# A change to a kernel

A Trainium2 kernel in Tile for eight cores. Each change is traced through the code before it is run; then its result is given, and at the end why.

## The inputs

From the reference program:

~~~python
D_MODEL = 1024
BATCH = 1
SEQ = 256
DEPTH = 2
EPS = 1e-6
GM_WIDTH = 512
GM_GROUPS = 4
GM_GROUP_DIM = GM_WIDTH // GM_GROUPS
GM_CHUNK = 128
SSM_INNER = 1024
SSM_HEAD_DIM = 64
SSM_HEADS = SSM_INNER // SSM_HEAD_DIM
SSM_GROUPS = 2
SSM_STATE = 128
SSM_CONV = 4
SSM_CONV_DIM = SSM_INNER + 2 * SSM_GROUPS * SSM_STATE
SSM_CHUNK = 128
DA_HEADS = 4
DA_HEAD_DIM = 64
DA_V_DIM = 2 * DA_HEAD_DIM
DA_QK_WIDTH = DA_HEADS * 2 * DA_HEAD_DIM
DA_WIDTH = DA_HEADS * DA_V_DIM
ROPE_DIM = DA_HEAD_DIM // 4
ROPE_THETA = 500000.0
Q_BLOCK = 128
N_BRANCH = 3
IN_SIZES = (GM_WIDTH, GM_WIDTH, SSM_INNER, SSM_CONV_DIM, SSM_HEADS, DA_QK_WIDTH, DA_QK_WIDTH, DA_WIDTH, N_BRANCH * D_MODEL)
IN_DIM = sum(IN_SIZES)
FFN_DIM = 2816
FFN_CONV = 3
kernel_name = 'hybrid_gmlp_ssd_diffattn_block'
~~~

The reference program's inputs, by name, type and shape, before any split over the cores:

~~~text
x: bfloat16 [1, 256, 1024]
attn_norm_g: bfloat16 [2, 1024]
w_in: bfloat16 [2, 1024, 8208]
gm_v_norm_g: bfloat16 [2, 512]
gm_w_s: bfloat16 [2, 4, 128, 128]
gm_b_s: bfloat16 [2, 4, 128]
ssm_conv_w: bfloat16 [2, 1536, 4]
ssm_conv_b: bfloat16 [2, 1536]
ssm_dt_bias: bfloat16 [2, 16]
ssm_a_log: bfloat16 [2, 16]
ssm_d: bfloat16 [2, 16]
ssm_norm_g: bfloat16 [2, 1024]
da_q_norm_g: bfloat16 [2, 64]
da_k_norm_g: bfloat16 [2, 64]
da_lambda: bfloat16 [2, 4, 64]
da_subln_g: bfloat16 [2, 128]
w_branch_a: bfloat16 [2, 512, 1024]
w_branch_b: bfloat16 [2, 1024, 1024]
w_branch_c: bfloat16 [2, 512, 1024]
w_out: bfloat16 [2, 1024, 1024]
ffn_norm_g: bfloat16 [2, 1024]
ffn_w_up: bfloat16 [2, 1024, 5632]
ffn_conv_w: bfloat16 [2, 5632, 3]
ffn_conv_b: bfloat16 [2, 5632]
ffn_w_down: bfloat16 [2, 2816, 1024]
~~~

## The kernel

This version passes the check below. Parts that the changes do not touch are left out, as marked.

~~~python
import contextlib
import math
import numpy as np
import ml_dtypes
import concourse.bass as bass
from concourse import mybir
AF = mybir.ActivationFunctionType
ALU = mybir.AluOpType
BF = mybir.dt.bfloat16
F32 = mybir.dt.float32
EPS = 1e-6
L = 2
GROUPS = [list(range(8))]
GC = 0.7978845608028654
def input_shard_spec():
    return {}
def _consts():
    U = np.triu(np.ones((128, 128), np.float32))
    ident = np.eye(128, dtype=np.float32)
    pos = np.arange(256, dtype=np.float32)
    inv = (1.0 / (500000.0 ** (np.arange(0, 16, 2, dtype=np.float32) / 16))).astype(np.float32)
    ang = pos[:, None] * inv[None, :]
# ... lines 23 to 29 left out
def kernel(tc, ins, outs):
    nc = tc.nc
    ins = {k: v[tuple(slice(None) for _ in v.shape)] for k, v in ins.items()}
    V, S, G, T = nc.vector, nc.scalar, nc.gpsimd, nc.tensor
    X = mybir.AxisListType.X
# ... lines 35 to 38 left out
    pid = nc.sync.partition_id()
    own = nc.tensor.partition_id() % 2
    with contextlib.ExitStack() as es:
# ... lines 42 to 45 left out
        def ps(shape, dt=F32):
            return pp.tile(shape, dt, name="p", tag="p")
        def sb(shape, dt, name, bufs=1):
            return wk.tile(shape, dt, name=name, tag=name, bufs=bufs)
        def P(shape, dt, name, tag=None):
            return pool.tile(shape, dt, name=name, tag=tag) if tag else pool.tile(shape, dt, name=name)
        def bcast(src):
            return src.partition_broadcast(128)
        sd = nc.sync.dma_start
# ... lines 55 to 60 left out
        ident, Ub, negL, ones = (cbt[:, 128 * i:128 * i + 128] for i in range(4))
# ... lines 62 to 70 left out
        def row(a, n, src, eng=None):
            (eng or nc.sync).dma_start(out=prw[0:1, a:a + n].rearrange("o (l c) -> o l c", l=L), in_=src.partition_broadcast(1))
# ... lines 73 to 75 left out
        cw = P([128, 3, L, 4], BF, "cw")
        brow = P([1, L, 3, 128], BF, "brow")
        gws = P([128, L, 128], BF, "gws")
        def win_tiles(l):
            return dict(wt=P([128, 8, 514], BF, f"wt{l}"),
                        wx=P([128, 8, 384], BF, f"wx{l}", "wx"), wz=P([128, 8, 128], BF, f"wz{l}", "wz"),
                        wg=P([128, 8, 384], BF, f"wg{l}", "wg"))
        def load_win(l, W, params):
            w = ins["w_in"][l].rearrange("(k p) c -> p k c", p=128)
            def d(o, off, n, pieces):
                st = 8 // pieces
                for i in range(pieces):
                    sd(out=o[:, st * i:st * i + st], in_=w[:, st * i:st * i + st, bass.ds(off, n)])
            big, small = (1, 1) if l == 0 else (4, 2)
            hd = (pid // 2) * 128
            wt, wx, wg = W["wt"], W["wx"], W["wg"]
            grp = pid // 4
            par = []
            if params:
                cbv = ins["ssm_conv_b"]
                offs = (pid * 128, grp * 128 + 1024, grp * 128 + 1280)
                par = [
                    lambda: sd(out=tabt[:, 64:96], in_=cf_d[:, bass.ds((pid % 2) * 32, 32)]),
                    lambda: row(1152, 4, ins["ssm_dt_bias"][:, bass.ds(pid * 2, 2)]),
                    lambda: row(1156, 4, ins["ssm_a_log"][:, bass.ds(pid * 2, 2)]),
                    lambda: sd(out=maskt, in_=mk_d[bass.ds((pid % 2) * 128, 128), :]),
                    lambda: sd(out=cw[:, 2], in_=ins["ssm_conv_w"][:, bass.ds(offs[2], 128), :].rearrange("l c k -> c l k")),
                    lambda: sd(out=brow[:, :, 2], in_=cbv[:, bass.ds(offs[2], 128)].partition_broadcast(1)),
                    lambda: sd(out=cw[:, 1], in_=ins["ssm_conv_w"][:, bass.ds(offs[1], 128), :].rearrange("l c k -> c l k")),
                    lambda: sd(out=brow[:, :, 1], in_=cbv[:, bass.ds(offs[1], 128)].partition_broadcast(1)),
                    lambda: sd(out=cw[:, 0], in_=ins["ssm_conv_w"][:, bass.ds(offs[0], 128), :].rearrange("l c k -> c l k")),
                    lambda: sd(out=brow[:, :, 0], in_=cbv[:, bass.ds(offs[0], 128)].partition_broadcast(1)),
                    lambda: sd(out=prw[0:1, 640:1152].rearrange("o (l v c) -> o l v c", l=L, v=4), in_=ins["da_lambda"].partition_broadcast(1)),
                    lambda: row(256, 128, ins["gm_v_norm_g"][:, bass.ds(pid * 64, 64)]),
                    lambda: row(384, 256, ins["da_subln_g"]),
                    lambda: row(1160, 4, ins["ssm_d"][:, bass.ds(pid * 2, 2)]),
                    lambda: sd(out=rows2[0:2, :], in_=ins["ssm_norm_g"][:, bass.ds(pid * 128, 128)]),
                    lambda: sd(out=rows2[2:4, :], in_=ins["gm_b_s"][:, bass.ds(pid // 2, 1), :].rearrange("l o t -> (l o) t")),
                    lambda: sd(out=gws[:], in_=ins["gm_w_s"][:, bass.ds(pid // 2, 1), :, :].rearrange("l o t s -> t (l o) s")),
                ]
            def p(n=1):
                for _ in range(n):
                    if par:
                        par.pop(0)()
            d(wt[:, :, 0:128], hd + 4112, 128, big)
            d(wt[:, :, 128:130], pid * 2 + 3584, 2, 1)
            p(1)
            d(wt[:, :, 130:258], hd + 3600, 128, big)
            p(2)
            d(wt[:, :, 258:386], hd + 4624, 128, big)
            d(wt[:, :, 386:450], pid * 64 + 512, 64, small)
            d(wt[:, :, 450:514], pid * 64, 64, small)
            p(1)
            d(wx[:, :, 256:384], grp * 128 + 3328, 128, big)
            p(2)
            d(wx[:, :, 128:256], grp * 128 + 3072, 128, big)
            p(2)
            d(wx[:, :, 0:128], pid * 128 + 2048, 128, big)
            p(9)
            d(W["wz"][:], pid * 128 + 1024, 128, big)
            for i in (0, 2, 1):
                d(wg[:, :, 128 * i:128 * i + 128], pid * 128 + (5136 + 1024 * i), 128, big)
        def load_branch(l):
            wa = P([128, 8, 128], BF, f"wa{l}")
            wc = P([128, 4, 128], BF, f"wc{l}")
            wb = P([128, 8, 128], BF, f"wb{l}")
            wo = P([128, 1024], BF, f"wo{l}")
            cs = bass.ds(pid * 128, 128)
            for i in range(2):
                k4 = slice(4 * i, 4 * i + 4)
                for hf in range(2):
                    sd(out=wa[64 * hf:64 * hf + 64, k4], in_=ins["w_branch_a"][l].rearrange("(k p) c -> p k c", p=64)[:, k4, cs])
            for i in range(2):
                k2 = slice(2 * i, 2 * i + 2)
                sd(out=wc[:, k2], in_=ins["w_branch_c"][l].rearrange("(k p) c -> p k c", p=128)[:, k2, cs])
            for i in range(4):
                k2 = slice(2 * i, 2 * i + 2)
                sd(out=wb[:, k2], in_=ins["w_branch_b"][l].rearrange("(k p) c -> p k c", p=128)[:, k2, cs])
            for i in range(2):
                sd(out=wo[:, 512 * i:512 * i + 512], in_=ins["w_out"][l, cs, 512 * i:512 * i + 512])
            return wa, wc, wb, wo
        def load_ffn(l):
            wup = P([128, 8, 2, 352], BF, f"wup{l}", "wup")
            wd = P([128, 3, 1024], BF, f"wd{l}", "wd")
            u = ins["ffn_w_up"][l].rearrange("(k p) c -> p k c", p=128)
            for q in range(4):
                for gv in range(2):
                    sd(out=wup[:, 2 * q:2 * q + 2, gv, :], in_=u[:, 2 * q:2 * q + 2, bass.ds(pid * 352 + gv * 2816, 352)])
            dn = ins["ffn_w_down"][l]
            for j in range(3):
                m = 128 if j < 2 else 96
                for i in range(2):
                    sd(out=wd[0:m, j, 512 * i:512 * i + 512], in_=dn[bass.ds(pid * 352 + 128 * j, m), 512 * i:512 * i + 512])
            return wup, wd
        win, br, ff = [None, None], [None, None], [None, None]
        win[0] = win_tiles(0)
        load_win(0, win[0], True)
        x32 = P([32, 1024], BF, "x32", "of")
        sd(out=x32[:], in_=x_in[0, bass.ds(pid * 32, 32), :])
        br[0] = load_branch(0)
# ... lines 176 to 178 left out
        fb = ins["ffn_conv_b"].rearrange("l (g c) -> l g c", g=2)
        def load_fconv(l):
            for gv in range(2):
                sd(out=fcw[:, l, gv, 0:2, :], in_=fw[l, gv, bass.ds(pid * 352, 256), :].rearrange("(j p) k -> p j k", p=128))
                sd(out=fcw[0:96, l, gv, 2, :], in_=fw[l, gv, bass.ds(pid * 352 + 256, 96), :])
                sd(out=fcb[:, l, gv, 0:2], in_=fb[l, gv, bass.ds(pid * 352, 256)].rearrange("(j p) -> p j", p=128))
                sd(out=fcb[0:96, l, gv, 2:3], in_=fb[l, gv, bass.ds(pid * 352 + 256, 96)].unsqueeze(1))
        gsc = P([1, 2], F32, "gsc")
        load_fconv(0)
        NS = 16
        hT = [P([128, 8, 256], BF, f"hT{l}") for l in range(L)]
# ... lines 190 to 203 left out
        bufs = [b] * L
# ... lines 205 to 207 left out
        shared += [outR[0][:], outR[1][:], xoR[:]]
        E = mybir.EngineType
        cc = es.enter_context(tc.collective(replica_groups=GROUPS, shared_outs=shared, sems=NS * L))
        es.enter_context(tc.manual_schedule(engines={E.PE, E.Activation, E.DVE, E.Pool}))
        def gather(dst, src, sem, pat="R P F -> S P R F"):
            inc = cc.remote_dma_broadcast_einops(dst, src, remote_sem=sem, repeat=pat)
            return lambda: cc.wait_inc(sem, inc, acquire=[dst])
        def a2a(dst, src, sem):
            inc = cc.remote_dma_broadcast_einops(dst, src, remote_sem=sem, rearrange="R P S F -> S P R F")
            return lambda: cc.wait_inc(sem, inc, acquire=[dst])
        epst = P([128, 1], F32, "epst")
        V.memset(epst[:], EPS)
        mhalf = P([128, 2], F32, "mhalf")
        V.memset(mhalf[:], -0.5)
        onesrow = P([1, 256], BF, "onesrow")
        V.memset(onesrow[:], 1.0)
# ... lines 224 to 231 left out
        def act_rsqrt(out, in_, n, shape, name):
            t = sb(shape, F32, "rl_" + name)
            S.activation(t[:], in_, AF.Ln, bias=epst[:, 0:1], scale=1.0 / n)
            S.activation(out, t[:], AF.Exp, scale=-0.5)
        def pool_rsqrt(out, ss, eps):
            G.tensor_scalar(out=ss[:], in0=ss[:], scalar1=eps, scalar2=None, op0=ALU.add)
            G.tensor_tensor(out=out[:], in0=ss[:], in1=mhalf[:, 0:ss.shape[1]], op=ALU.pow)
        def warm(n):
            if n == 0:
                return
            p = ps([128, 512])
            for _ in range(n):
                T.matmul(p[:], lhsT=ident, rhs=cbt[:, 0:512], start=True, stop=True)
# ... lines 245 to 253 left out
        rs0 = P([128, 2], F32, "rs0")
        junk = sb([128, 2, 1024], BF, "junk")
        S.activation(junk[:, 0, :], xt[:, 0, :], AF.Square, accum_out=ss0[:, 0:1])
        V.scalar_tensor_tensor(out=junk[:, 1, :], in0=xt[:, 1, :], scalar=1.0, in1=xt[:, 1, :], op0=ALU.mult, op1=ALU.mult, accum_out=ss0[:, 1:2])
        act_rsqrt(rs0[:], ss0[:], 1024, [128, 2], "x")
        warm(4)
        attn_g = cols[:, 0:16].rearrange("p (l k) -> p l k", l=L)
        ffn_g = cols[:, 16:32].rearrange("p (l k) -> p l k", l=L)
# ... lines 262 to 265 left out
        V.tensor_scalar(out=pbs[:, 0:128], in0=ppr[:, 0:128], scalar1=0.125, scalar2=None, op0=ALU.mult)
# ... lines 267 to 281 left out
        identf = P([128, 128], F32, "identf")
        def setup_rope(l):
            for u in range(3):
                qi = 0 if u == 2 else 1
                A = pbs[:].rearrange("p (q l d) -> p q l d", q=2, l=L)[:, qi, l]
                bA = lambda a, b: A[:, a:b].unsqueeze(1).to_broadcast([128, 2, b - a])
                bT = lambda t, n: t.unsqueeze(1).to_broadcast([128, 2, n])
                cos, sin = tab[:, u, 0, :], tab[:, u, 1, :]
                rA, rB = ropeA[:, l, u], ropeB[:, l, u]
                G.tensor_copy(rA[:, :, 16:64], bA(16, 64))
                G.tensor_tensor(out=rA[:, :, 0:16], in0=bA(0, 16), in1=bT(cos, 16), op=ALU.mult)
                G.tensor_tensor(out=rB[:, :, 0:8], in0=bA(8, 16), in1=bT(sin[:, 0:8], 8), op=ALU.mult)
                G.tensor_tensor(out=rB[:, :, 8:16], in0=bA(0, 8), in1=bT(sin[:, 8:16], 8), op=ALU.mult)
        setup_rope(0)
        cwf = P([128, 3, L, 4], F32, "cwf")
        browh = P([1, L, 3, 128], BF, "browh")
        dtbf = P([128, L, 2], F32, "dtbf")
        aneg = P([128, L, 2], F32, "aneg")
        vgh = P([128, L, 64], F32, "vgh")
        gbh = P([128, L], F32, "gbh")
# ... lines 302 to 304 left out
        sgf = P([128, L, 128], F32, "sgf")
        diag = P([128, L, 3, 4, 128], BF, "diag")
        nlam = P([128, L], F32, "nlam")
        gwT = P([128, L, 128], BF, "gwT")
        fcwf = P([128, L, 2, 3, 3], F32, "fcwf")
        fcbf = P([128, L, 2, 3], F32, "fcbf")
        xres = P([128, 8, 32], F32, "xres")
        def setup_conv(l, i, e):
            for k in range(4):
                e.tensor_scalar(out=diag[:, l, i, k, :], in0=ident, scalar1=cwf[:, i, l, k:k + 1], scalar2=None, op0=ALU.mult)
        def setup_dt():
            p = ps([128, 8])
            T.matmul(p[:], lhsT=onesrow[0:1, 0:128], rhs=prw[0:1, 1152:1160], start=True, stop=True)
            V.tensor_copy(dtbf[:].rearrange("p l h -> p (l h)"), p[:, 0:4])
            S.activation(aneg[:].rearrange("p l h -> p (l h)"), p[:, 4:8], AF.Exp)
        lm3 = sb([1, L, 2], F32, "lm3")
        def setup_lam():
            lamv = prw[0:1, 640:1152].rearrange("o (l v c) -> o l v c", l=L, v=4)
            t1 = sb([1, L, 2, 64], F32, "lm1")
            V.tensor_tensor(out=t1[:], in0=lamv[:, :, 0::2, :], in1=lamv[:, :, 1::2, :], op=ALU.mult)
            t2 = sb([1, L, 2], F32, "lm2")
            V.tensor_reduce(out=t2[:], in_=t1[:], axis=X, op=ALU.add)
            S.activation(lm3[:], t2[:], AF.Exp)
        def setup_nlam():
            t4 = sb([1, L], F32, "lm4")
            for l in range(L):
                V.scalar_tensor_tensor(out=t4[:, l:l + 1], in0=lm3[:, l, 1:2], scalar=-lam_init[l], in1=lm3[:, l, 0:1], op0=ALU.add, op1=ALU.subtract)
            q = ps([128, L])
            T.matmul(q[:], lhsT=onesf[:], rhs=t4[:], start=True, stop=True)
            V.tensor_copy(nlam[:], q[:])
        def setup_misc():
            p = ps([128, 384])
            T.matmul(p[:], lhsT=onesrow[0:1, 0:128], rhs=prw[0:1, 256:640], start=True, stop=True)
            V.tensor_scalar(out=vgh[:].rearrange("p l c -> p (l c)"), in0=p[:, 0:128], scalar1=0.5 * math.sqrt(512.0), scalar2=None, op0=ALU.mult)
            for l in range(L):
                V.tensor_scalar(out=sgf[:, l], in0=p[:, 128 + 128 * l:256 + 128 * l], scalar1=(1.0 - lam_init[l]) * math.sqrt(128.0), scalar2=None, op0=ALU.mult)
        def setup_gw(l):
            pw = ps([128, 128], BF)
            T.transpose(pw[:], gws[:, l, :], ident)
            V.tensor_tensor(out=gwT[:, l, :], in0=pw[:], in1=Ub, op=ALU.mult)
        def sum_norm_send(bufs2, waits, rscale, xc, gcol, B, sems, fill, xname, extra=None):
            x1 = sb([128, 8, 32], F32, xname)
            sq = sb([128, 8, 32], BF, "nsq")
            pr = [ps([128, 128]), ps([128, 128])]
            ws = []
            for half in range(2):
                waits[half]()
                hk = slice(4 * half, 4 * half + 4)
                for r in range(8):
                    T.matmul(pr[half][:], lhsT=ident, rhs=bufs2[half][:, r, :], start=(r == 0), stop=(r == 7))
                V.scalar_tensor_tensor(out=x1[:, hk, :].rearrange("p k t -> p (k t)"), in0=pr[half][:], scalar=rscale, in1=xc[:, hk, :].rearrange("p k t -> p (k t)"), op0=ALU.mult, op1=ALU.add)
                S.activation(sq[:, hk, :], x1[:, hk, :], AF.Square)
                xg = sb([128, 4, 32], BF, f"nxg{half}", bufs=2)
                V.tensor_tensor(out=xg[:], in0=x1[:, hk, :], in1=gcol[:, hk].unsqueeze(2).to_broadcast([128, 4, 32]), op=ALU.mult)
                ws.append(gather(B["h2a" if half == 0 else "h2b"][:], xg[:], sems[half], "R P k t -> S P k (R t)"))
            warm(fill[0])
            pn = ps([128, 32])
            for k in range(8):
                T.matmul(pn[:], lhsT=ones, rhs=sq[:, k, :], start=(k == 0), stop=(k == 7))
            rs = sb([128, 32], BF, "nrs", bufs=2)
            act_rsqrt(rs[:], pn[:], 1024, [128, 32], "n")
            ws.append(gather(B["rsr"][:], rs[:], sems[2]))
            if extra:
                extra(x1)
            warm(fill[1])
            return x1, ws
        def scale_rows(dst, B, ws):
            ws[0]()
            ws[1]()
            ws[2]()
            rsb = B["rsr"][:].rearrange("p r t -> p (r t)").unsqueeze(1)
            G.tensor_tensor(out=dst[:, 7:8, :], in0=B["h2b"][:, 3:4, :], in1=rsb, op=ALU.mult)
            for a, n in ((0, 1), (1, 1), (2, 2), (4, 2), (6, 1)):
                src = B["h2a"][:, a:a + n, :] if a < 4 else B["h2b"][:, a - 4:a - 4 + n, :]
                V.tensor_tensor(out=dst[:, a:a + n, :], in0=src, in1=rsb.to_broadcast([128, n, 256]), op=ALU.mult)
# ... lines 380 to 386 left out
        def layer(l, xc, wait_h, hooks, late):
            sems = cc.sems[NS * l:NS * l + NS]
            B = bufs[l]
            W = win[l]
            wt, wx, wz, wg = (W[n] for n in ("wt", "wx", "wz", "wg"))
            wa, wc, wb, wo = br[l]
            h = hT[l]
            if wait_h:
                scale_rows(h, B, wait_h)
            pk = ps([128, 2, 130])
            pq = ps([128, 128])
            for k in range(8):
                for c in range(2):
                    T.matmul(pk[:, c, :], lhsT=h[:, k, 128 * c:128 * c + 128], rhs=wt[:, k, 0:130], start=(k == 0 and c == 0), stop=(k == 7), skip_group_check=True)
            for k in range(8):
                T.matmul(pq[:], lhsT=h[:, k, bass.ds(own * 128, 128)], rhs=wt[:, k, 130:258], start=(k == 0), stop=(k == 7))
            if l == 0:
                setup_dt()
            vg = sb([128, 2, 256], BF, "vg")
            va, gin = vg[:, :, 0:128], vg[:, :, 128:256]
            pv = [None, None]
# ... lines 408 to 456 left out
            def xproj(i):
                xp[i] = ps([128, 256])
                for k in range(8):
                    T.matmul(xp[i][:], lhsT=wx[:, k, 128 * i:128 * i + 128], rhs=h[:, k, :], start=(k == 0), stop=(k == 7))
            xs = [sb([128, 256], BF, f"xs{i}") for i in range(3)]
            pcv, th = [None] * 3, [None] * 3
            def conv(i):
                p = pcv[i] = ps([128, 256])
                T.matmul(p[:], lhsT=browh[:, l, i, :], rhs=onesrow[:], start=True, stop=False)
                for j in range(4):
                    sh = 3 - j
                    T.matmul(p[:, sh:256], lhsT=diag[:, l, i, j, :], rhs=xbc[i][:, 0:256 - sh], start=False, stop=(j == 3))
            def conv_tanh(i):
                th[i] = sb([128, 256], BF, f"th{i}")
                S.activation(th[i][:], pcv[i][:], AF.Tanh)
            def conv_out(i):
                V.scalar_tensor_tensor(out=xs[i][:], in0=th[i][:], scalar=1.0, in1=pcv[i][:], op0=ALU.add, op1=ALU.mult)
# ... lines 474 to 478 left out
            gq = sb([128, 2, 128], F32, "gq")
# ... lines 480 to 494 left out
            prow = pr_.tile([128, 4, 128], F32, name="prow", tag="prow")
# ... lines 496 to 502 left out
                V.tensor_reduce(out=nmx[:, m:m + 1], in_=psc[m][:], axis=X, op=ALU.max, negate=True)
            for m in range(2):
                S.activation(Pm[:, m, :], psc[m][:], AF.Exp, bias=nmx[:, m:m + 1], accum_out=sm[:, m:m + 1])
            S.copy(xbc[1][:], xp[1][:])
            xproj(0)
            conv(1)
            conv_tanh(2)
            S.activation(gq[:], gq[:], AF.Tanh)
            if l == 0:
                setup_nlam()
            rsm = sb([128, 2], F32, "rsm")
            V.reciprocal(rsm[:], sm[:])
            dg = sb([128, 2, 128], BF, "dg")
            V.tensor_scalar(out=dg[:, 0, :], in0=ident, scalar1=rsm[:, 0:1], scalar2=None, op0=ALU.mult)
            V.tensor_scalar(out=dg[:, 1, :], in0=ident, scalar1=rsm[:, 1:2], scalar2=nlam[:, l:l + 1], op0=ALU.mult, op1=ALU.mult)
            ppt = ps([128, 2, 128])
            for kb in range(2):
                for m in range(2):
                    T.matmul(ppt[:, kb, :], lhsT=Pm[:, m, 128 * kb:128 * kb + 128], rhs=dg[:, m, :], start=(m == 0), stop=(m == 1))
            conv_out(2)
            uv = sb([128, 2, 128], F32, "uv")
            V.scalar_tensor_tensor(out=uv[:], in0=gq[:], scalar=1.0, in1=gin, op0=ALU.add, op1=ALU.mult)
            nacs = sb([128, 4], F32, "nacs")
            V.tensor_scalar(out=nacs[:], in0=pac[:], scalar1=-1.0, scalar2=None, op0=ALU.mult)
            S.copy(xbc[0][:], xp[0][:])
# ... lines 528 to 531 left out
            conv_tanh(1)
            conv_out(1)
            hooks[1]()
            PT = sb([128, 2, 128], BF, "PT")
            S.copy(PT[:], ppt[:])
            po = ps([128, 128])
            for kb in range(2):
                T.matmul(po[:], lhsT=PT[:, kb, :], rhs=va[:, kb, :], start=(kb == 0), stop=(kb == 1))
            conv(0)
            ssv = sb([128, 2], F32, "ssv", bufs=2)
            jv = sb([128, 64], F32, "jv")
            for c in range(2):
                S.activation(jv[:], uv[:, c, 0:64], AF.Square, accum_out=ssv[:, c:c + 1])
            w_st = gather(B["st"][:], ssv[:], sems[0])
            dec = sb([128, 4, 128], BF, "dec")
            def decay(i):
                S.activation(dec[:, i, :], prow[:, i, :], AF.Exp, bias=nacs[:, i:i + 1])
            conv_tanh(0)
            sso = sb([128, 1], F32, "sso")
            jo = sb([128, 128], F32, "jo")
            S.activation(jo[:], po[:], AF.Square, accum_out=sso[:, 0:1])
            rso = sb([128, 1], F32, "rso")
            pool_rsqrt(rso, sso, 128 * EPS)
            pcb = ps([128, 2, 128])
            for c in range(2):
                T.matmul(pcb[:, c, :], lhsT=xs[1][:, 128 * c:128 * c + 128], rhs=xs[2][:, 128 * c:128 * c + 128], start=True, stop=True)
            pbt = ps([128, 128], BF)
            T.transpose(pbt[:], xs[1][:, 0:128], ident)
            conv_out(0)
            decay(0)
            decay(1)
            btok = sb([128, 128], BF, "btok")
            S.copy(btok[:], pbt[:])
            decay(2)
            decay(3)
            pxt = ps([128, 2, 128], BF)
            for c in range(2):
                T.transpose(pxt[:, c, :], xs[0][:, 128 * c:128 * c + 128], ident)
            pz = ps([128, 256])
            for k in range(8):
                T.matmul(pz[:], lhsT=wz[:, k, :], rhs=h[:, k, :], start=(k == 0), stop=(k == 7))
            MT = sb([128, 4, 128], BF, "MT")
            def mt(c):
                V.tensor_tensor(out=MT[:, 2 * c:2 * c + 2, :], in0=dec[:, 2 * c:2 * c + 2, :], in1=pcb[:, c, :].unsqueeze(1).to_broadcast([128, 2, 128]), op=ALU.mult)
            mt(0)
            xdt = sb([128, 4, 64], BF, "xdt")
            V.tensor_tensor(out=xdt[:], in0=pxt[:].rearrange("p c (h d) -> p (c h) d", h=2), in1=dt[:].unsqueeze(2).to_broadcast([128, 4, 64]), op=ALU.mult)
            xde = sb([128, 2, 64], BF, "xde")
            V.tensor_tensor(out=xde[:], in0=xdt[:, 0:2, :], in1=dec[:, 0:2, 127:128].to_broadcast([128, 2, 64]), op=ALU.mult)
            mt(1)
            Ch = sb([128, 2, 128], BF, "Ch")
            V.tensor_tensor(out=Ch[:], in0=erow[:], in1=xs[2][:, 128:256].unsqueeze(1).to_broadcast([128, 2, 128]), op=ALU.mult)
            w_st()
            sst = sb([128, 2], F32, "sst")
            V.tensor_reduce(out=sst[:], in_=B["st"][:].rearrange("p r c -> p c r"), axis=X, op=ALU.add)
            rsv = sb([128, 2], F32, "rsv")
            pool_rsqrt(rsv, sst, 4 * 512 * EPS)
            pst = ps([128, 128])
            T.matmul(pst[:], lhsT=btok[:], rhs=xde[:].rearrange("p h d -> p (h d)"), start=True, stop=True)
            prev = sb([128, 2, 64], BF, "prev")
            S.copy(prev[:].rearrange("p h d -> p (h d)"), pst[:])
            py = ps([128, 256])
            for hh in range(2):
# ... lines 595 to 598 left out
                T.matmul(o[:, 128:256], lhsT=prev[:, hh, :], rhs=Ch[:, hh, :], start=False, stop=True, tile_position=tp)
            tz = sb([128, 256], BF, "tz")
            S.activation(tz[:], pz[:], AF.Tanh, scale=0.5)
            hooks[2]()
            yo = sb([128, 2, 128], BF, "yo")
            V.scalar_tensor_tensor(out=yo[:, 0, :], in0=po[:], scalar=rso[:, 0:1], in1=sgf[:, l, :], op0=ALU.mult, op1=ALU.mult)
            vn = sb([128, 2, 64], BF, "vn")
            for c in range(2):
                V.scalar_tensor_tensor(out=vn[:, c, :], in0=uv[:, c, 0:64], scalar=rsv[:, c:c + 1], in1=vgh[:, l, :], op0=ALU.mult, op1=ALU.mult)
            pm = ps([128, 2, 64])
            T.matmul(pm[:].rearrange("p c d -> p (c d)"), lhsT=gwT[:, l, :], rhs=vn[:].rearrange("p c d -> p (c d)"), start=True, stop=True)
            V.scalar_tensor_tensor(out=yo[:, 1, :].rearrange("p (c d) -> p c d", c=2), in0=pm[:], scalar=gbh[:, l:l + 1], in1=uv[:, :, 64:128], op0=ALU.add, op1=ALU.mult)
            pyo = ps([128, 2, 128], BF)
            for c in range(2):
                T.transpose(pyo[:, c, :], yo[:, c, :], ident)
            oaS = sb([128, 2, 128], BF, "oaS", bufs=2)
            S.copy(oaS[:], pyo[:])
            w_oa = gather(B["oa"][:], oaS[:].rearrange("p c t -> p (c t)"), sems[1])
            tg = sb([128, 3, 256], BF, "tg")
            pg = [None] * 3
            def gate(i):
                pg[i] = ps([128, 256])
                for k in range(8):
                    T.matmul(pg[i][:], lhsT=wg[:, k, 128 * i:128 * i + 128], rhs=h[:, k, :], start=(k == 0), stop=(k == 7))
            def gate_tanh(i):
                S.activation(tg[:, i, :], pg[i][:], AF.Tanh, scale=0.5)
# ... lines 625 to 638 left out
            for c in range(2):
                T.matmul(psy[:, c:c + 1], lhsT=ysq[:, 128 * c:128 * c + 128], rhs=ones[:, 0:1], start=True, stop=True)
            ssy = sb([128, 2], F32, "ssy", bufs=2)
            S.copy(ssy[:], psy[:])
            w_sy = gather(B["sy"][:], ssy[:], sems[3])
            gate_tanh(0)
            gate_tanh(2)
# ... lines 646 to 654 left out
            for c in range(2):
                for hd in range(4):
                    T.matmul(Pac[c][:, 1, :], lhsT=wc[:, hd, :], rhs=B["oa"][:, 2 * hd + c, 0:128], start=False, stop=(hd == 3), skip_group_check=True)
            ma = sb([128, 2, 2, 128], F32, "ma")
            for c in range(2):
                V.scalar_tensor_tensor(out=ma[:, c], in0=tg[:, 0::2, 128 * c:128 * c + 128], scalar=1.0, in1=Pac[c][:], op0=ALU.add, op1=ALU.mult)
            mrg = sb([128, 2, 128], BF, "mrg")
            V.tensor_tensor(out=mrg[:], in0=ma[:, :, 0, :], in1=ma[:, :, 1, :], op=ALU.add)
            w_yz()
            Pb = ps([128, 256])
            for k in range(8):
                T.matmul(Pb[:], lhsT=wb[:, k, :], rhs=B["yz"][:, k, :], start=(k == 0), stop=(k == 7))
            w_sy()
            if l == 0:
                sd(out=gsc[0:1, 0:2], in_=B["sy"][0:1, 0, :])
                ff[0] = load_ffn(0)
            wup, wd = ff[l]
            sty = sb([128, 2], F32, "sty")
            V.tensor_reduce(out=sty[:], in_=B["sy"][:].rearrange("p r c -> p c r"), axis=X, op=ALU.add)
            rsy = sb([128, 2], F32, "rsy")
            pool_rsqrt(rsy, sty, 4 * 1024 * EPS)
            pw = [ps([128, 2, 256]) for _ in range(4)]
            def wout(rhs, first):
                for kk in range(8):
                    T.matmul(pw[kk // 2][:, kk % 2, :], lhsT=wo[:, 128 * kk:128 * kk + 128], rhs=rhs, start=(first and kk % 2 == 0), stop=not first, skip_group_check=True)
# ... lines 680 to 702 left out
                xo = sb([32, 8, 128], BF, "xo")
                V.tensor_copy(xo[:], pf[:])
                w_xo[0] = a2a(xoR[:], xo[:], sems[9])
            x1, w_h2 = sum_norm_send((B["m0"], B["m1"]), wm, 0.5, xc, ffn_g[:, l], B, sems[10:13], (2, 8), "x1", send_res if l == 1 else None)
            S.preload_act_table_set("silu_and_others")
            late[0]()
            h2 = h2s
            scale_rows(h2, B, w_h2)
            late[1]()
            act = [sb([128, 256], BF, f"act{j}") for j in range(3)]
            for j in range(3):
                m = 128 if j < 2 else 96
# ... lines 715 to 730 left out
            if l == 0:
# ... lines 732 to 740 left out
                        wr[q // 2] = a2a(B[f"rs{q // 2}"][:], rS[q // 2][:].rearrange("p s k t -> p s (k t)"), sems[7 + q // 2])
                S.preload_act_table_set("natural_log_exp_and_others")
                warm(8)
                return sum_norm_send((B["rs0"], B["rs1"]), wr, 1.0, x1, attn_g[:, 1], B, sems[13:16], (2, 8), "x2")
            pd = [ps([128, 512]) for _ in range(4)]
            for j in range(3):
                m = 128 if j < 2 else 96
# ... lines 748 to 773 left out
        def setup_cols():
            pc = ps([128, 8], BF)
            T.transpose(pc[:, 0:4], rows2[:], ident[0:4, 0:4])
            V.tensor_copy(cols2[:], pc[:, 0:4])
            V.tensor_scalar(out=gbh[:], in0=cols2[:, 2:4], scalar1=0.5, scalar2=None, op0=ALU.mult)
            pdc = ps([128, L])
            dv = prw[0:1, 1160:1164].rearrange("o (l h) -> o l h", h=2)
            for hh in range(2):
                T.matmul(pdc[:], lhsT=selr[0:1, hh, :], rhs=dv[:, :, hh], start=(hh == 0), stop=(hh == 1))
            V.tensor_copy(dcol[:], pdc[:])
        def hook_a0():
            V.tensor_scalar(out=browh[:], in0=brow[:], scalar1=0.5, scalar2=None, op0=ALU.mult)
            V.tensor_scalar(out=cwf[:], in0=cw[:], scalar1=0.5, scalar2=None, op0=ALU.mult)
            setup_conv(0, 2, V)
            setup_conv(0, 1, G)
            setup_lam()
        def hook_b0():
            setup_conv(0, 0, V)
            setup_misc()
        def mid0():
            setup_gw(0)
            setup_cols()
            pxr = ps([128, 8, 32], BF)
            for k in range(8):
                T.transpose(pxr[:, k, :], x32[:, 128 * k:128 * k + 128], ident[0:32, 0:32])
            V.tensor_copy(xres[:], pxr[:])
            setup_gw(1)
            pre_ffn(0)
            G.tensor_scalar(out=identf[:], in0=ident, scalar1=32.0, scalar2=None, op0=ALU.mult)
        def pre_ffn(l):
            for src, dst in ((fcw, fcwf), (fcb, fcbf)):
                G.tensor_copy(dst[:, l, :, 0:2], src[:, l, :, 0:2])
                G.tensor_copy(dst[0:96, l, :, 2], src[0:96, l, :, 2])
        def late0():
            for i in (2, 1, 0):
                setup_conv(1, i, V)
        def late1():
            G.tensor_copy(cbt[0:32, 864:896], ident[0:32, 0:32])
            setup_rope(1)
        nop = lambda: None
        win[1] = win_tiles(1)
        x2, w_h = layer(0, xres, None, (hook_a0, hook_b0, mid0), (late0, late1))
        load_win(1, win[1], False)
        br[1] = load_branch(1)
        load_fconv(1)
        ff[1] = load_ffn(1)
        layer(1, x2, w_h, (nop, nop, lambda: pre_ffn(1)), (nop, nop))
~~~

## The check

Each version is built for the chip and then run in the instruction-level simulator with its race detector on. The run must end, and the outputs must be finite and agree with the reference within bounds. A version can fail by a data race, a semaphore race, a deadlock, NaN or inf, wrong values, a read of memory that it has not written, or a refusal by the build. The simulator fills memory that was never written with NaN and refuses most reads of bytes that still belong to an earlier tile. Tile gives a tile its slot at its first write; tiles of one tag take their slots in the order in which the code first writes them, while other ready work may be reordered; a deadlock over slots is found when the kernel is built.

## Change 1, to the kernel above

~~~diff
--- before.py
+++ after.py
@@ -80,7 +80,7 @@
             return dict(wt=P([128, 8, 514], BF, f"wt{l}"),
                         wx=P([128, 8, 384], BF, f"wx{l}", "wx"), wz=P([128, 8, 128], BF, f"wz{l}", "wz"),
                         wg=P([128, 8, 384], BF, f"wg{l}", "wg"))
-        def load_win(l, W, params):
+        def load_win(l, W, params, part=None):
             w = ins["w_in"][l].rearrange("(k p) c -> p k c", p=128)
             def d(o, off, n, pieces):
                 st = 8 // pieces
@@ -117,6 +117,11 @@
                 for _ in range(n):
                     if par:
                         par.pop(0)()
+            if part == 1:
+                d(W["wz"][:], pid * 128 + 1024, 128, big)
+                for i in (0, 2, 1):
+                    d(wg[:, :, 128 * i:128 * i + 128], pid * 128 + (5136 + 1024 * i), 128, big)
+                return
             d(wt[:, :, 0:128], hd + 4112, 128, big)
             d(wt[:, :, 128:130], pid * 2 + 3584, 2, 1)
             p(1)
@@ -132,6 +137,8 @@
             p(2)
             d(wx[:, :, 0:128], pid * 128 + 2048, 128, big)
             p(9)
+            if part == 0:
+                return
             d(W["wz"][:], pid * 128 + 1024, 128, big)
             for i in (0, 2, 1):
                 d(wg[:, :, 128 * i:128 * i + 128], pid * 128 + (5136 + 1024 * i), 128, big)
@@ -183,7 +190,8 @@
                 sd(out=fcw[0:96, l, gv, 2, :], in_=fw[l, gv, bass.ds(pid * 352 + 256, 96), :])
                 sd(out=fcb[:, l, gv, 0:2], in_=fb[l, gv, bass.ds(pid * 352, 256)].rearrange("(j p) -> p j", p=128))
                 sd(out=fcb[0:96, l, gv, 2:3], in_=fb[l, gv, bass.ds(pid * 352 + 256, 96)].unsqueeze(1))
-        gsc = P([1, 2], F32, "gsc")
+        gsc = P([1, 1], F32, "gsc")
+        gsb = P([1, 1], BF, "gsb")
         load_fconv(0)
         NS = 16
         hT = [P([128, 8, 256], BF, f"hT{l}") for l in range(L)]
@@ -208,7 +216,7 @@
         shared += [outR[0][:], outR[1][:], xoR[:]]
         E = mybir.EngineType
         cc = es.enter_context(tc.collective(replica_groups=GROUPS, shared_outs=shared, sems=NS * L))
-        es.enter_context(tc.manual_schedule(engines={E.PE, E.Activation, E.DVE, E.Pool}))
+        es.enter_context(tc.manual_schedule(engines={E.PE, E.Activation, E.DVE, E.Pool, E.SP}))
         def gather(dst, src, sem, pat="R P F -> S P R F"):
             inc = cc.remote_dma_broadcast_einops(dst, src, remote_sem=sem, repeat=pat)
             return lambda: cc.wait_inc(sem, inc, acquire=[dst])
@@ -217,6 +225,8 @@
             return lambda: cc.wait_inc(sem, inc, acquire=[dst])
         epst = P([128, 1], F32, "epst")
         V.memset(epst[:], EPS)
+        epss = P([128, 1], F32, "epss")
+        V.memset(epss[:], 4 * 1024 * EPS / 8)
         mhalf = P([128, 2], F32, "mhalf")
         V.memset(mhalf[:], -0.5)
         onesrow = P([1, 256], BF, "onesrow")
@@ -293,6 +303,7 @@
                 G.tensor_tensor(out=rB[:, :, 0:8], in0=bA(8, 16), in1=bT(sin[:, 0:8], 8), op=ALU.mult)
                 G.tensor_tensor(out=rB[:, :, 8:16], in0=bA(0, 8), in1=bT(sin[:, 8:16], 8), op=ALU.mult)
         setup_rope(0)
+        G.tensor_scalar(out=identf[:], in0=ident, scalar1=32.0, scalar2=None, op0=ALU.mult)
         cwf = P([128, 3, L, 4], F32, "cwf")
         browh = P([1, L, 3, 128], BF, "browh")
         dtbf = P([128, L, 2], F32, "dtbf")
@@ -309,9 +320,13 @@
         fcwf = P([128, L, 2, 3, 3], F32, "fcwf")
         fcbf = P([128, L, 2, 3], F32, "fcbf")
         xres = P([128, 8, 32], F32, "xres")
-        def setup_conv(l, i, e):
+        def setup_conv(i):
+            V.tensor_scalar(out=cwf[:, i], in0=cw[:, i], scalar1=0.5, scalar2=None, op0=ALU.mult)
+            V.tensor_scalar(out=browh[:, :, i], in0=brow[:, :, i], scalar1=0.5, scalar2=None, op0=ALU.mult)
+            setup_diag(0, i)
+        def setup_diag(l, i):
             for k in range(4):
-                e.tensor_scalar(out=diag[:, l, i, k, :], in0=ident, scalar1=cwf[:, i, l, k:k + 1], scalar2=None, op0=ALU.mult)
+                V.tensor_scalar(out=diag[:, l, i, k, :], in0=ident, scalar1=cwf[:, i, l, k:k + 1], scalar2=None, op0=ALU.mult)
         def setup_dt():
             p = ps([128, 8])
             T.matmul(p[:], lhsT=onesrow[0:1, 0:128], rhs=prw[0:1, 1152:1160], start=True, stop=True)
@@ -324,7 +339,7 @@
             V.tensor_tensor(out=t1[:], in0=lamv[:, :, 0::2, :], in1=lamv[:, :, 1::2, :], op=ALU.mult)
             t2 = sb([1, L, 2], F32, "lm2")
             V.tensor_reduce(out=t2[:], in_=t1[:], axis=X, op=ALU.add)
-            S.activation(lm3[:], t2[:], AF.Exp)
+            return lambda: S.activation(lm3[:], t2[:], AF.Exp)
         def setup_nlam():
             t4 = sb([1, L], F32, "lm4")
             for l in range(L):
@@ -368,6 +383,8 @@
                 extra(x1)
             warm(fill[1])
             return x1, ws
+        def gate_loads(buf):
+            sd(out=(gsc if buf.dtype == F32 else gsb)[0:1, 0:1], in_=buf)
         def scale_rows(dst, B, ws):
             ws[0]()
             ws[1]()
@@ -389,10 +406,16 @@
             B = bufs[l]
             W = win[l]
             wt, wx, wz, wg = (W[n] for n in ("wt", "wx", "wz", "wg"))
-            wa, wc, wb, wo = br[l]
             h = hT[l]
             if wait_h:
                 scale_rows(h, B, wait_h)
+                gate_loads(B["rsr"][0:1, 0, 0:1])
+                load_win(1, W, False, 1)
+                br[1] = load_branch(1)
+                load_fconv(1)
+            wa, wc, wb, wo = br[l]
+            if l == 0:
+                setup_dt()
             pk = ps([128, 2, 130])
             pq = ps([128, 128])
             for k in range(8):
@@ -400,8 +423,6 @@
                     T.matmul(pk[:, c, :], lhsT=h[:, k, 128 * c:128 * c + 128], rhs=wt[:, k, 0:130], start=(k == 0 and c == 0), stop=(k == 7), skip_group_check=True)
             for k in range(8):
                 T.matmul(pq[:], lhsT=h[:, k, bass.ds(own * 128, 128)], rhs=wt[:, k, 130:258], start=(k == 0), stop=(k == 7))
-            if l == 0:
-                setup_dt()
             vg = sb([128, 2, 256], BF, "vg")
             va, gin = vg[:, :, 0:128], vg[:, :, 128:256]
             pv = [None, None]
@@ -503,25 +524,32 @@
                 V.tensor_reduce(out=nmx[:, m:m + 1], in_=psc[m][:], axis=X, op=ALU.max, negate=True)
             for m in range(2):
                 S.activation(Pm[:, m, :], psc[m][:], AF.Exp, bias=nmx[:, m:m + 1], accum_out=sm[:, m:m + 1])
+            if l == 0:
+                setup_lam()()
             S.copy(xbc[1][:], xp[1][:])
             xproj(0)
+            if l == 0:
+                setup_nlam()
             conv(1)
             conv_tanh(2)
-            S.activation(gq[:], gq[:], AF.Tanh)
-            if l == 0:
-                setup_nlam()
             rsm = sb([128, 2], F32, "rsm")
             V.reciprocal(rsm[:], sm[:])
             dg = sb([128, 2, 128], BF, "dg")
             V.tensor_scalar(out=dg[:, 0, :], in0=ident, scalar1=rsm[:, 0:1], scalar2=None, op0=ALU.mult)
             V.tensor_scalar(out=dg[:, 1, :], in0=ident, scalar1=rsm[:, 1:2], scalar2=nlam[:, l:l + 1], op0=ALU.mult, op1=ALU.mult)
+            S.activation(gq[:], gq[:], AF.Tanh)
+            uv = sb([128, 2, 128], F32, "uv")
+            V.scalar_tensor_tensor(out=uv[:], in0=gq[:], scalar=1.0, in1=gin, op0=ALU.add, op1=ALU.mult)
+            ssv = sb([128, 2], F32, "ssv", bufs=2)
+            jv = sb([128, 64], F32, "jv")
+            for c in range(2):
+                S.activation(jv[:], uv[:, c, 0:64], AF.Square, accum_out=ssv[:, c:c + 1])
+            w_st = gather(B["st"][:], ssv[:], sems[0])
             ppt = ps([128, 2, 128])
             for kb in range(2):
                 for m in range(2):
                     T.matmul(ppt[:, kb, :], lhsT=Pm[:, m, 128 * kb:128 * kb + 128], rhs=dg[:, m, :], start=(m == 0), stop=(m == 1))
             conv_out(2)
-            uv = sb([128, 2, 128], F32, "uv")
-            V.scalar_tensor_tensor(out=uv[:], in0=gq[:], scalar=1.0, in1=gin, op0=ALU.add, op1=ALU.mult)
             nacs = sb([128, 4], F32, "nacs")
             V.tensor_scalar(out=nacs[:], in0=pac[:], scalar1=-1.0, scalar2=None, op0=ALU.mult)
             S.copy(xbc[0][:], xp[0][:])
@@ -532,44 +560,54 @@
             conv_tanh(1)
             conv_out(1)
             hooks[1]()
+            conv(0)
             PT = sb([128, 2, 128], BF, "PT")
             S.copy(PT[:], ppt[:])
             po = ps([128, 128])
             for kb in range(2):
                 T.matmul(po[:], lhsT=PT[:, kb, :], rhs=va[:, kb, :], start=(kb == 0), stop=(kb == 1))
-            conv(0)
-            ssv = sb([128, 2], F32, "ssv", bufs=2)
-            jv = sb([128, 64], F32, "jv")
-            for c in range(2):
-                S.activation(jv[:], uv[:, c, 0:64], AF.Square, accum_out=ssv[:, c:c + 1])
-            w_st = gather(B["st"][:], ssv[:], sems[0])
             dec = sb([128, 4, 128], BF, "dec")
             def decay(i):
                 S.activation(dec[:, i, :], prow[:, i, :], AF.Exp, bias=nacs[:, i:i + 1])
+            decay(0)
+            decay(1)
+            pcb = ps([128, 2, 128])
+            for c in range(2):
+                T.matmul(pcb[:, c, :], lhsT=xs[1][:, 128 * c:128 * c + 128], rhs=xs[2][:, 128 * c:128 * c + 128], start=True, stop=True)
+            pbt = ps([128, 128], BF)
+            T.transpose(pbt[:], xs[1][:, 0:128], ident)
+            uvg = sb([128, 2, 64], F32, "uvg")
+            G.tensor_tensor(out=uvg[:], in0=uv[:, :, 0:64], in1=vgh[:, l, :].unsqueeze(1).to_broadcast([128, 2, 64]), op=ALU.mult)
+            w_st()
+            sst = sb([128, 2], F32, "sst")
+            V.tensor_reduce(out=sst[:], in_=B["st"][:].rearrange("p r c -> p c r"), axis=X, op=ALU.add)
+            rsv = sb([128, 2], F32, "rsv")
+            pool_rsqrt(rsv, sst, 4 * 512 * EPS)
+            vn = sb([128, 2, 64], BF, "vn")
+            for c in range(2):
+                G.tensor_scalar(out=vn[:, c, :], in0=uvg[:, c, :], scalar1=rsv[:, c:c + 1], scalar2=None, op0=ALU.mult)
             conv_tanh(0)
+            conv_out(0)
+            decay(2)
+            btok = sb([128, 128], BF, "btok")
+            S.copy(btok[:], pbt[:])
+            decay(3)
             sso = sb([128, 1], F32, "sso")
             jo = sb([128, 128], F32, "jo")
             S.activation(jo[:], po[:], AF.Square, accum_out=sso[:, 0:1])
             rso = sb([128, 1], F32, "rso")
             pool_rsqrt(rso, sso, 128 * EPS)
-            pcb = ps([128, 2, 128])
-            for c in range(2):
-                T.matmul(pcb[:, c, :], lhsT=xs[1][:, 128 * c:128 * c + 128], rhs=xs[2][:, 128 * c:128 * c + 128], start=True, stop=True)
-            pbt = ps([128, 128], BF)
-            T.transpose(pbt[:], xs[1][:, 0:128], ident)
-            conv_out(0)
-            decay(0)
-            decay(1)
-            btok = sb([128, 128], BF, "btok")
-            S.copy(btok[:], pbt[:])
-            decay(2)
-            decay(3)
+            pz = ps([128, 256])
+            def zproj(a, b):
+                for k in range(a, b):
+                    T.matmul(pz[:], lhsT=wz[:, k, :], rhs=h[:, k, :], start=(k == 0), stop=(k == 7))
+            zproj(0, 3)
             pxt = ps([128, 2, 128], BF)
             for c in range(2):
                 T.transpose(pxt[:, c, :], xs[0][:, 128 * c:128 * c + 128], ident)
-            pz = ps([128, 256])
-            for k in range(8):
-                T.matmul(pz[:], lhsT=wz[:, k, :], rhs=h[:, k, :], start=(k == 0), stop=(k == 7))
+            zproj(3, 6)
+            pm = ps([128, 2, 64])
+            T.matmul(pm[:].rearrange("p c d -> p (c d)"), lhsT=gwT[:, l, :], rhs=vn[:].rearrange("p c d -> p (c d)"), start=True, stop=True)
             MT = sb([128, 4, 128], BF, "MT")
             def mt(c):
                 V.tensor_tensor(out=MT[:, 2 * c:2 * c + 2, :], in0=dec[:, 2 * c:2 * c + 2, :], in1=pcb[:, c, :].unsqueeze(1).to_broadcast([128, 2, 128]), op=ALU.mult)
@@ -578,16 +616,15 @@
             V.tensor_tensor(out=xdt[:], in0=pxt[:].rearrange("p c (h d) -> p (c h) d", h=2), in1=dt[:].unsqueeze(2).to_broadcast([128, 4, 64]), op=ALU.mult)
             xde = sb([128, 2, 64], BF, "xde")
             V.tensor_tensor(out=xde[:], in0=xdt[:, 0:2, :], in1=dec[:, 0:2, 127:128].to_broadcast([128, 2, 64]), op=ALU.mult)
+            yo = sb([128, 2, 128], BF, "yo")
+            V.scalar_tensor_tensor(out=yo[:, 1, :].rearrange("p (c d) -> p c d", c=2), in0=pm[:], scalar=gbh[:, l:l + 1], in1=uv[:, :, 64:128], op0=ALU.add, op1=ALU.mult)
             mt(1)
+            V.scalar_tensor_tensor(out=yo[:, 0, :], in0=po[:], scalar=rso[:, 0:1], in1=sgf[:, l, :], op0=ALU.mult, op1=ALU.mult)
             Ch = sb([128, 2, 128], BF, "Ch")
             V.tensor_tensor(out=Ch[:], in0=erow[:], in1=xs[2][:, 128:256].unsqueeze(1).to_broadcast([128, 2, 128]), op=ALU.mult)
-            w_st()
-            sst = sb([128, 2], F32, "sst")
-            V.tensor_reduce(out=sst[:], in_=B["st"][:].rearrange("p r c -> p c r"), axis=X, op=ALU.add)
-            rsv = sb([128, 2], F32, "rsv")
-            pool_rsqrt(rsv, sst, 4 * 512 * EPS)
             pst = ps([128, 128])
             T.matmul(pst[:], lhsT=btok[:], rhs=xde[:].rearrange("p h d -> p (h d)"), start=True, stop=True)
+            zproj(6, 8)
             prev = sb([128, 2, 64], BF, "prev")
             S.copy(prev[:].rearrange("p h d -> p (h d)"), pst[:])
             py = ps([128, 256])
@@ -599,17 +636,8 @@
                 T.matmul(o[:, 128:256], lhsT=prev[:, hh, :], rhs=Ch[:, hh, :], start=False, stop=True, tile_position=tp)
             tz = sb([128, 256], BF, "tz")
             S.activation(tz[:], pz[:], AF.Tanh, scale=0.5)
-            hooks[2]()
-            yo = sb([128, 2, 128], BF, "yo")
-            V.scalar_tensor_tensor(out=yo[:, 0, :], in0=po[:], scalar=rso[:, 0:1], in1=sgf[:, l, :], op0=ALU.mult, op1=ALU.mult)
-            vn = sb([128, 2, 64], BF, "vn")
-            for c in range(2):
-                V.scalar_tensor_tensor(out=vn[:, c, :], in0=uv[:, c, 0:64], scalar=rsv[:, c:c + 1], in1=vgh[:, l, :], op0=ALU.mult, op1=ALU.mult)
-            pm = ps([128, 2, 64])
-            T.matmul(pm[:].rearrange("p c d -> p (c d)"), lhsT=gwT[:, l, :], rhs=vn[:].rearrange("p c d -> p (c d)"), start=True, stop=True)
-            V.scalar_tensor_tensor(out=yo[:, 1, :].rearrange("p (c d) -> p c d", c=2), in0=pm[:], scalar=gbh[:, l:l + 1], in1=uv[:, :, 64:128], op0=ALU.add, op1=ALU.mult)
             pyo = ps([128, 2, 128], BF)
-            for c in range(2):
+            for c in (1, 0):
                 T.transpose(pyo[:, c, :], yo[:, c, :], ident)
             oaS = sb([128, 2, 128], BF, "oaS", bufs=2)
             S.copy(oaS[:], pyo[:])
@@ -639,7 +667,7 @@
             for c in range(2):
                 T.matmul(psy[:, c:c + 1], lhsT=ysq[:, 128 * c:128 * c + 128], rhs=ones[:, 0:1], start=True, stop=True)
             ssy = sb([128, 2], F32, "ssy", bufs=2)
-            S.copy(ssy[:], psy[:])
+            S.activation(ssy[:], psy[:], AF.Identity, bias=epss[:, 0:1])
             w_sy = gather(B["sy"][:], ssy[:], sems[3])
             gate_tanh(0)
             gate_tanh(2)
@@ -655,24 +683,24 @@
             for c in range(2):
                 for hd in range(4):
                     T.matmul(Pac[c][:, 1, :], lhsT=wc[:, hd, :], rhs=B["oa"][:, 2 * hd + c, 0:128], start=False, stop=(hd == 3), skip_group_check=True)
-            ma = sb([128, 2, 2, 128], F32, "ma")
-            for c in range(2):
-                V.scalar_tensor_tensor(out=ma[:, c], in0=tg[:, 0::2, 128 * c:128 * c + 128], scalar=1.0, in1=Pac[c][:], op0=ALU.add, op1=ALU.mult)
-            mrg = sb([128, 2, 128], BF, "mrg")
-            V.tensor_tensor(out=mrg[:], in0=ma[:, :, 0, :], in1=ma[:, :, 1, :], op=ALU.add)
             w_yz()
             Pb = ps([128, 256])
             for k in range(8):
                 T.matmul(Pb[:], lhsT=wb[:, k, :], rhs=B["yz"][:, k, :], start=(k == 0), stop=(k == 7))
             w_sy()
-            if l == 0:
-                sd(out=gsc[0:1, 0:2], in_=B["sy"][0:1, 0, :])
-                ff[0] = load_ffn(0)
+            gate_loads(B["sy"][0:1, 0, 0:1])
+            ff[l] = load_ffn(l)
             wup, wd = ff[l]
             sty = sb([128, 2], F32, "sty")
             V.tensor_reduce(out=sty[:], in_=B["sy"][:].rearrange("p r c -> p c r"), axis=X, op=ALU.add)
             rsy = sb([128, 2], F32, "rsy")
-            pool_rsqrt(rsy, sty, 4 * 1024 * EPS)
+            G.tensor_tensor(out=rsy[:], in0=sty[:], in1=mhalf[:], op=ALU.pow)
+            ma = sb([128, 2, 2, 128], F32, "ma")
+            for c in range(2):
+                V.scalar_tensor_tensor(out=ma[:, c], in0=tg[:, 0::2, 128 * c:128 * c + 128], scalar=1.0, in1=Pac[c][:], op0=ALU.add, op1=ALU.mult)
+            mrg = sb([128, 2, 128], BF, "mrg")
+            V.tensor_tensor(out=mrg[:], in0=ma[:, :, 0, :], in1=ma[:, :, 1, :], op=ALU.add)
+            hooks[2]()
             pw = [ps([128, 2, 256]) for _ in range(4)]
             def wout(rhs, first):
                 for kk in range(8):
@@ -703,11 +731,15 @@
                 xo = sb([32, 8, 128], BF, "xo")
                 V.tensor_copy(xo[:], pf[:])
                 w_xo[0] = a2a(xoR[:], xo[:], sems[9])
-            x1, w_h2 = sum_norm_send((B["m0"], B["m1"]), wm, 0.5, xc, ffn_g[:, l], B, sems[10:13], (2, 8), "x1", send_res if l == 1 else None)
+            x1, w_h2 = sum_norm_send((B["m0"], B["m1"]), wm, 0.5, xc, ffn_g[:, l], B, sems[10:13], (2, 4), "x1", send_res if l == 1 else None)
             S.preload_act_table_set("silu_and_others")
             late[0]()
             h2 = h2s
             scale_rows(h2, B, w_h2)
+            if l == 0:
+                gate_loads(B["rsr"][0:1, 0, 0:1])
+                win[1] = win_tiles(1)
+                load_win(1, win[1], False, 0)
             late[1]()
             act = [sb([128, 256], BF, f"act{j}") for j in range(3)]
             for j in range(3):
@@ -741,7 +773,7 @@
                         wr[q // 2] = a2a(B[f"rs{q // 2}"][:], rS[q // 2][:].rearrange("p s k t -> p s (k t)"), sems[7 + q // 2])
                 S.preload_act_table_set("natural_log_exp_and_others")
                 warm(8)
-                return sum_norm_send((B["rs0"], B["rs1"]), wr, 1.0, x1, attn_g[:, 1], B, sems[13:16], (2, 8), "x2")
+                return sum_norm_send((B["rs0"], B["rs1"]), wr, 1.0, x1, attn_g[:, 1], B, sems[13:16], (2, 4), "x2")
             pd = [ps([128, 512]) for _ in range(4)]
             for j in range(3):
                 m = 128 if j < 2 else 96
@@ -782,39 +814,30 @@
                 T.matmul(pdc[:], lhsT=selr[0:1, hh, :], rhs=dv[:, :, hh], start=(hh == 0), stop=(hh == 1))
             V.tensor_copy(dcol[:], pdc[:])
         def hook_a0():
-            V.tensor_scalar(out=browh[:], in0=brow[:], scalar1=0.5, scalar2=None, op0=ALU.mult)
-            V.tensor_scalar(out=cwf[:], in0=cw[:], scalar1=0.5, scalar2=None, op0=ALU.mult)
-            setup_conv(0, 2, V)
-            setup_conv(0, 1, G)
-            setup_lam()
+            setup_conv(2)
+            setup_conv(1)
         def hook_b0():
-            setup_conv(0, 0, V)
+            setup_conv(0)
             setup_misc()
-        def mid0():
             setup_gw(0)
             setup_cols()
+        def hook_c0():
             pxr = ps([128, 8, 32], BF)
             for k in range(8):
                 T.transpose(pxr[:, k, :], x32[:, 128 * k:128 * k + 128], ident[0:32, 0:32])
             V.tensor_copy(xres[:], pxr[:])
             setup_gw(1)
             pre_ffn(0)
-            G.tensor_scalar(out=identf[:], in0=ident, scalar1=32.0, scalar2=None, op0=ALU.mult)
         def pre_ffn(l):
             for src, dst in ((fcw, fcwf), (fcb, fcbf)):
                 G.tensor_copy(dst[:, l, :, 0:2], src[:, l, :, 0:2])
                 G.tensor_copy(dst[0:96, l, :, 2], src[0:96, l, :, 2])
         def late0():
             for i in (2, 1, 0):
-                setup_conv(1, i, V)
+                setup_diag(1, i)
         def late1():
             G.tensor_copy(cbt[0:32, 864:896], ident[0:32, 0:32])
             setup_rope(1)
         nop = lambda: None
-        win[1] = win_tiles(1)
-        x2, w_h = layer(0, xres, None, (hook_a0, hook_b0, mid0), (late0, late1))
-        load_win(1, win[1], False)
-        br[1] = load_branch(1)
-        load_fconv(1)
-        ff[1] = load_ffn(1)
+        x2, w_h = layer(0, xres, None, (hook_a0, hook_b0, hook_c0), (late0, late1))
         layer(1, x2, w_h, (nop, nop, lambda: pre_ffn(1)), (nop, nop))
~~~

### Trace

1. Hunks in order.
- `load_win` gains `part`: 0 loads wt and wx, 1 loads wz and wg.
- `gsc` shrinks to [1,1]; `gsb` is a BF [1,1].
- SP joins `manual_schedule`.
- `epss` holds 4*1024*EPS/8.
- `identf` is written after `setup_rope(0)`.
- `setup_conv(i)` scales its own slice; `setup_diag` makes diag. `setup_lam` returns its Exp.
- `gate_loads` reads one element of `B["rsr"]` or `B["sy"]` by DMA.
- Layer start: gate, part 1, `br[1]`, `load_fconv(1)` in layer 1; `setup_dt` precedes `pk`.
- The lam/nlam, gq, uv, ssv and st gather blocks move up; `conv(0)` precedes `po`; `vn` goes to Pool through `uvg`; pz is cut into three; yo and pm move up.
- `ssy` adds epss; rsy is one pow; ma, mrg and `hooks[2]` follow rsy.
- Layer 0 gates on rsr after `scale_rows` and loads part 0 there. Fills fall from 8 to 4.
- The hooks are regrouped and the tail loads removed.

2. Are the parts complete? Part 0 returns after `p(9)`, so wt and wx are filled; part 1 fills wz and wg at offsets 0, 256 and 128. For l = 0, `part` is None and everything loads. `big` is 4 for l = 1, so `st` is 2. wx1 shares tag "wx" with wx0, whose readers are the `xproj` calls, far earlier. wz and wg of layer 1 are first written in layer 1, after layer 0 finished reading them. `br[1]` is set before `wa, wc, wb, wo = br[l]`, and `ff[1]` before `wup, wd = ff[l]`. No name is missing.

3. Setup values. `hook_a0` runs `setup_conv(2)` and `(1)`; `hook_b0` runs `(0)` before `conv(0)`. Each writes `cwf[:, i]` for both layers, so `setup_diag(1, i)` finds its data. `vgh`, `gwT[:, 0]`, `gbh` and `dcol` are all made in `hook_b0`, ahead of uvg, pm and yo. `gwT[:, 1]`, `xres` and `fcwf[:, 0]` come from `hook_c0`, ahead of `sum_norm_send` and layer 1.

4. Arithmetic of the epsilon. Each core adds 4096*EPS/8 to ssy; the reduce over r = 0..7 sums eight, giving 4096*EPS, the amount that `pool_rsqrt(rsy, sty, 4 * 1024 * EPS)` added. `mhalf[:]` is [128,2], like rsy. The bias is a [128,1] fp32 operand and psy is read by ScalarE, which may read PSUM.

5. vn: uv times vgh, then times rsv, is the same product. `uvg`, `vgh`, `uv` and `rsv` are SBUF tiles, so Pool touches no PSUM. rsv is written by Pool's pow and read by Pool; Tile generates the semaphore.

6. Can the moved engine orders wait in a ring? First trip, ACT: Pm Exps, lm3 Exp (needs DVE's t2, traced before), xbc1 copy, tanh 2, gq tanh, squares (need uv on DVE, after dg), xbc0 copy. PE: xproj(0), nlam's q, conv(1), ppt. q needs t4, which needs lm3; dg needs nlam and comes before uv. Every edge points to earlier code. Later, DVE stops at the st reduce for peers, but each peer sends st before its own wait. Pool runs rsv, vn, then rso. PE runs zproj(0,3), pxt, zproj(3,6), pm (needs vn), pst, zproj(6,8). No edge turns back.

7. PSUM slots. At pm the live printed tiles are po, pcb, pz, pxt and pm, with pbt released by the btok copy and prow in its own pool. py's wait is served by pbt, pm, po, pcb or pxt, whose readers all precede it. The slot count of `pp` is left out, but no reader of an older tile stands behind a newer tile's write here. Pb is now written while both Pac tiles are live, and ma sits behind `w_sy`; ssy was sent earlier and does not need Pb, so ma is reached. The split pz group keeps k = 0 as its only start, and the transposes between write other tiles, hence other banks.

8. SP order. The gate on sy waits for peers' sy, sent before. The gate on rsr follows `scale_rows`. Whichever engine issues the sends, each awaited one stands earlier in the code. No ring appears.

9. Gate reads against the next remote write. `bufs = [b] * L`, and one layer uses `B["rsr"]` twice: the FFN norm (`sems[10:13]`) and, in layer 0, the closing norm (`sems[13:16]`). The new layer 0 gate `sd(out=...gsb..., in_=buf)` reads partition 0 of rsr after the first arrival. A peer overwrites those bytes in its second `gather(B["rsr"][:], rs[:], sems[2])`. What tells the peer that this DMA read has finished?

10. The peer's second send follows its `waits[0]()` and `waits[1]()`, which are the rs0 and rs1 arrivals from this core. Those sends hang on the FFN results, hence on the V and G reads of rsr in `scale_rows`. They do not hang on gsb, which no printed line reads. The loads behind the gate fill wt1 and wx1, first read in layer 1, after the second rsr has come in. A later wait on the gate's DMA semaphore therefore does not come in time on the printed path. SP's issue order alone tells the peers nothing about the gate's read. This core's own broadcast may wait for its local reader, but that does not hold back seven peers.

11. The other gates by contrast. The sy gate is followed by `load_ffn(l)`: 8 + 6 DMAs that layer 0's FFN consumes, so a count shared with one of them could order it before layer 1's sy. The layer 1 rsr gate is followed by part 1 and `br[1]`, consumed in that layer before the next rsr. Only the layer 0 rsr gate has all its followers unread until after the overwrite.

12. Does hidden code close step 10? Lines 715 to 730 and 732 to 740 are left out, as are `_consts`, evac and `send_res` in part. A wait there on a wt1 or gsb load would be needed, and printed code gives no reason for one. Whether the collective layer adds a reader release across cores is not shown either.

13. Weighing. Values, slots and engine orders close. The riskiest access is the layer 0 gate's DMA read of rsr, which no printed line orders before the peers' next broadcast into the same bytes. In time the read is short and the overwrite comes a whole FFN later, so values would stay right, but the race detector goes by order. The forecast is a data race, with real doubt because the collective's own ordering is unseen.

Verdict before the run: it fails with a data race (chance of passing: 45 in 100).

### Result

The version failed with a data race.

~~~text
concourse.bass_interp.WorkerRaceCondition: Worker process crashed during simulation: 2 (exit code 1), 3 (exit code 1), 4 (exit code 1), 5 (exit code 1), 6 (exit code 1), 7 (exit code 1), 8 (exit code 1)
Worker 2 raised bass_rust.RaceCondition: Multi-core race on rsr_202: prior op issued by core 1, current op issued by core 0 (detected on core 1)
WRITE(rsr_202) without proper synchronization with prior op READ(rsr_202) that updates DMAHW2_88 to 160, but this WRITE only waited on DMAHW2_88 >= 144. The prior op is SDMA packets on HWDGE queue of SP (qSPDynamicHW) engines 0 (#68 on engine 0).
Prior Instruction I-910 :  SP DMACopy wait:S[DMAHW2_88]>=144 out=[dt.bfloat16@gsb_182_set:[[1, 1], [1, 1]]] in=[dt.bfloat16@rsr_202_set:[[256, 1], [1, 1]]] queue=qSPDynamicHW mode=Copy oob_is_err=True cce_op=AluOpType.bypass single_packet=False ant_dge_precooked=False  update:S[DMAHW2_88]+=16 layer=timed_kernel
Current Instruction I-1141 :  PL RemoteDMABroadcastHostgenTriggerAnt wait:S[Activation_88]>=68 out=[dt.bfloat16@rsr_202_set:[[256, 128], [1, 256]]] in=[dt.bfloat16@nrs_1137_set:[[32, 128], [1, 32]]] contiguous_bytes=64 remote_sem=116 remote_sem_name=collective_15_88 local_sem_update=SyncUpdate(sync_type='semaphore', id=147, ant_name='DMAHOSTGEN2_88', update_mode='sem-add-imm', update_value=16, update_reg=None) src_stride_d=0 src_stride_i=262144 src_stride_j=0 dst_stride_s=64 dst_stride_i=262144 dst_stride_j=0 dim_i=128 dim_j=1 dst_shared=False cce=0 cce_dtype=0 replica_group_size=8 port_peer_o [cut]
Prior Instruction Traceback:
File "kernel.py", line 842, in kernel
x2, w_h = layer(0, xres, None, (hook_a0, hook_b0, hook_c0), (late0, late1))
File "kernel.py", line 740, in layer
gate_loads(B["rsr"][0:1, 0, 0:1])
File "kernel.py", line 387, in gate_loads
sd(out=(gsc if buf.dtype == F32 else gsb)[0:1, 0:1], in_=buf)
~~~

## Trying a fix

Steps 9 and 10 found it: I-910, core 1's `gsb` gate, reads `rsr_202` and raises DMAHW2_88 to 160; core 0's I-1141 (message cut) is ordered only after 144. Gates should read this core's scaled rows. Layer 1's gate, ordered only through its followers' counts, gets the same cure.

~~~diff
--- before.py
+++ after.py
@@ -410,5 +410,5 @@
             if wait_h:
                 scale_rows(h, B, wait_h)
-                gate_loads(B["rsr"][0:1, 0, 0:1])
+                gate_loads(h[0:1, 0, 0:1])
                 load_win(1, W, False, 1)
                 br[1] = load_branch(1)
@@ -738,5 +738,5 @@
             scale_rows(h2, B, w_h2)
             if l == 0:
-                gate_loads(B["rsr"][0:1, 0, 0:1])
+                gate_loads(h2[0:1, 0, 0:1])
                 win[1] = win_tiles(1)
                 load_win(1, win[1], False, 0)
~~~

The gates still hold SP until DVE has scaled row block 0, which needs `rsr`, but no DMA reads `rsr` any more. The rows read are written by this core alone, so Tile orders the next write. No tile is added. `h2s` is declared in left-out lines; it is likely BF like `hT`, and `gate_loads` also handles F32. The sy gates stay, with fourteen FFN loads behind each. A fault in layer 1 that the crash hid is the main risk. Chance of passing: 82 in 100.

The patched version passed the check.

The run confirms that reading this core's scaled rows removes the race, and that layer 1 as patched raises no report in the check; no chip ran it. The patch cures the fault. Each gate now waits for the `h2a` half and DVE's first product too, not for `rsr` alone. The layer 1 hunk was not tested alone, so its need is not proven. The sy gates passed unchanged. That `h2s` is BF was a guess at left-out lines.

## Why change 1 failed

The message applies this rule: a remote write must be ordered after the completion of every earlier read of its bytes. `cc.wait_inc` does not give that order: it makes this core's later accesses of the acquired buffer wait for the arrival. Before the change no printed SP DMA read rsr. Its sy gate was followed by `load_ffn(0)`, whose weights layer 0 consumes before the next sy (a likely reason why that gate passed).

On a chip the short read precedes the overwrite by a whole FFN and feeds only an unread scratch tile, so only the checker objects.

The trace in hindsight. The forecast was right, and steps 9 and 10 decided it.

Step 11's count of 8 + 6 DMAs stands: `load_ffn` issues 4 × 2 + 3 × 2 = 14. Step 1 is wrong that the lam and gq blocks move up: the gq Tanh moves down, behind `setup_nlam` and `dg`, and `setup_lam` leaves `hook_a0`, which must run before `conv(1)` reads its diag, for a later place behind the Pm Exps. Step 6 lists the new order rightly. Step 7 has a false clause, that no reader of an older tile stands behind a newer tile's write: `mt(1)` reads pcb, and the yo line after it reads po, both behind the DVE line that reads the newer pm, and ma reads Pac after Pb is written. The version was built and simulated, so no slot deadlock came of it.

Step 12 left open whether hidden lines or the collective layer order the read; the result settles that they do not. Step 7 rests on an unprinted slot count, and step 11's reason for the sy gate was a guess about a shared semaphore. The failing run stopped at rsr. The patched version keeps both sy gates and passed, so the check finds layer 0's ordered before layer 1's sy, though not by which path. It moved the layer 1 rsr gate too, so whether that gate was ordered in its old form stays unsettled.

To carry over. When a change adds a local read of a buffer that peers write again, within a layer or across layers, check that something each peer waits for before that write depends on the read's completion; dependence on other readers of the buffer is not enough unless their completion also shows that this read has finished.
